# A change to a kernel

A Trainium2 kernel in raw Bass. Each change is traced through the code before it is run; then its result is given, and at the end why.

## The inputs

From the reference program:

~~~python
D_MODEL = 1024
BATCH = 1
SEQ = 256
DEPTH = 2
N_A = DEPTH // 2
N_B = DEPTH - N_A
M_HEADS = 4
M_DQK = 128
M_DV = D_MODEL // M_HEADS
M_CHUNK = 64
M_SPLITS = [M_HEADS * M_DQK, 2 * M_HEADS * M_DQK, 2 * M_HEADS * M_DQK + M_HEADS * M_DV,
            2 * M_HEADS * M_DQK + 2 * M_HEADS * M_DV, 2 * M_HEADS * M_DQK + 2 * M_HEADS * M_DV + M_HEADS]
M_IN = 2 * M_HEADS * M_DQK + 2 * M_HEADS * M_DV + 2 * M_HEADS
A_HEADS = 8
A_DH = D_MODEL // A_HEADS
ROT_DIM = A_DH // 4
ROPE_THETA = 500000.0
MOBA_BLOCK = 256
MOBA_TOPK = 3
Q_BLOCK = 128
D_FF = 2816
CONV_W = 3
EPS = 1e-6
D_CONV = 512
CONV_WIDTH = 31
N_HEADS = 8
D_HEAD_OUT = 64
D_ATTN = N_HEADS * D_HEAD_OUT
D_MIX = D_CONV + D_ATTN
Q_LORA = 256
KV_LORA = 128
N_IDX_HEADS = 8
D_IDX = 64
TOPK_MAX = 256
N_BUCKETS = 32
MAX_DISTANCE = 128
SPLIT_SIZES = (D_CONV, D_CONV, D_CONV, Q_LORA, KV_LORA, D_IDX, N_IDX_HEADS, D_ATTN)
D_IN_PROJ = sum(SPLIT_SIZES)
_drawn_inputs = setup_inputs
def setup_inputs(seed=0):
    out = dict(first_inputs(seed))
    for name, value in second_inputs(seed + 1).items():
        if name != "x":
            out[name + "_2"] = value
    return out
def setup_inputs(seed=0):
    import zlib
    import numpy as np
    out = dict(_drawn_inputs(seed))
    spreads = {}
    factors = {'kv_norm': 3.752,
     'k_norm': 4.663,
     'b_norm': 5.331,
     'b_q_norm': 4.8,
     'f_conv_b': 2.697,
     'conv_b_2': 3.037,
     'conv_ln_b_2': 4.277,
     'conv_ln_g_2': 2.87,
     'q_norm_g_2': 3.891,
     'kv_norm_g_2': 4.371,
     'g_post_2': 2.717}
    for name, (base, spread) in spreads.items():
        noise = np.random.default_rng([zlib.crc32(name.encode()), seed]).standard_normal(out[name].shape)
        drawn = base * np.exp(spread * noise) if base else spread * noise
        out[name] = __import__('jax').numpy.asarray(drawn.astype(out[name].dtype))
    for name, factor in factors.items():
        out[name] = (out[name] * factor).astype(out[name].dtype)
    return out
~~~

## The kernel

This version passes the check below. Parts that the changes do not touch are left out, as marked.

~~~python
from contextlib import ExitStack
import numpy as np
import concourse.bass as bass
from concourse import mybir
F32 = mybir.dt.float32
ALU = mybir.AluOpType
ACT = mybir.ActivationFunctionType
AX = mybir.AxisListType
P = 128
T = 256
TB = T // P
D = 1024
DC = D // P
# ... lines 14 to 26 left out
IDX_ORDER = ((0, 2), (1, 3), (4, 6), (5, 7), (0, 2, 4, 6), (1, 3, 5, 7))
# ... lines 28 to 32 left out
DIAG = P + T
# ... lines 34 to 92 left out
def model(nc, I, out):
    with ExitStack() as ctx:
# ... lines 95 to 97 left out
        def S(name):
            if name not in sems:
                sems[name] = ctx.enter_context(nc.semaphore(name))
            return sems[name]
# ... lines 102 to 105 left out
        xg = sb("xg", [P, DC, T])
        sq = sb("sq", [P, DC, T])
# ... lines 108 to 118 left out
        pb = [ctx.enter_context(nc.psum_tensor(f"bank{i}", [P, 512], F32)) for i in range(8)]
        def W(a, b):
            return work[:, a:b]
        def pc(name, w, at=0):
# ... lines 123 to 126 left out
        def three(ap, n):
            return ap.rearrange("p (a b) -> p a b", a=n)
        ident = pc("ident", P)
# ... lines 130 to 149 left out
        a_kt, a_qt = three(W(2048, 4096), TB), three(W(4096, 6144), TB)
        a_v = three(W(6144, 8192), TB)
# ... lines 152 to 154 left out
        a_rot = [W(10240 + 256 * i, 10496 + 256 * i).rearrange("p (b h d) -> p b h d", b=TB, h=8)
# ... lines 156 to 169 left out
        sc_sb = [sqf[:, DIAG * i:DIAG * (i + 1)] for i in range(2)]
        p_sb = [sqf[:, DIAG * (2 + i):DIAG * (3 + i)] for i in range(2)]
        pt_sb = [sqf[:, DIAG * 4:DIAG * 5], nwt[:, 0:DIAG]]
        x_rows = three(sqf, TB)
# ... lines 174 to 176 left out
        am = fr[:, 3072:6144].rearrange("p (h t) -> p h t", h=8)
        y2 = three(fr[:, 6144:8192], DC)
# ... lines 179 to 184 stand in the diff
        wcol = fr[:, 11584:11600].rearrange("p (a b) -> p a b", a=TB)
        best = fr[:, 11600:11616].rearrange("p (a b) -> p a b", a=TB)
        widx_row = fr[:, 11616:11872]
        b_cq = three(W(0, 512), 2)
        b_kv = W(512, 768)
# ... lines 190 to 196 stand in the diff
        b_a = W(6144, 6144 + CC * (T + TAPS - 1)).rearrange("p (c t) -> p c t", c=CC)
# ... lines 198 to 204 stand in the diff
        h_tok = hT[:, :, :].rearrange("p a b -> p (a b)").rearrange("p (b n) -> p b n", b=TB)
        rstd_one = rstd[:, 0:T + 1]
        gains = [(sml[:, 148:156], sml[:, 172:180]), (sml[:, 156:164], sml[:, 164:172])]
        b_ytok = W(2048, 4096).rearrange("p (b n) -> p b n", b=TB)
        diag = three(ms[:, 0:T], TB)
# ... lines 210 to 240 left out
        for l in range(DEPTH):
            n = 32 + 16 * l
            w = I["w_in_2"][l]
            for i, c in enumerate((O_VAL, O_GATE, O_CQ)):
# ... lines 245 to 247 left out
            for i, c in enumerate((O_VAL + 256, O_GATE + 256)):
# ... lines 249 to 251 left out
            for i, c in enumerate((O_GA, O_GA + 256, O_GC, O_GC + 256)):
# ... lines 253 to 258 left out
        ring_count, before = [], []
        for n, parts in enumerate(loads):
# ... lines 261 to 264 left out
        def arrived(eng, n):
            eng.wait_ge(S(f"ring{place(n)}"), ring_count[n])
# ... lines 267 to 272 stand in the diff
        def sums_on_pe(l, i):
            return 4 + 5 * l + i + 1
# ... lines 275 to 280 left out
        def _(sp):
            def load(n):
                if before[n] is not None:
                    product(sp, before[n])
                for dst, src in loads[n]:
                    sp.dma_start(dst, src).then_inc(S(f"ring{place(n)}"), 16)
            def load_up(f, i, par, first=False):
                up = I["f_w_up"][f].rearrange("(k p) n -> p k n", p=P)
                if not first:
                    sp.wait_ge(S("up_done"), FF_STEPS * f + i - 1)
                for j, c in enumerate((i * 256, D_FF + i * 256)):
                    sp.dma_start(fring[:, par, j, :].rearrange("p (k n) -> p k n", k=8),
                                 up[:, :, bass.ds(c, 256)]).then_inc(S(f"f_up{par}"), 16)
            def load_down(f, i, par, first=False):
                down = I["f_w_down"][f].rearrange("(k p) n -> p k n", p=P)
                if not first:
                    sp.wait_ge(S("down_done"), FF_STEPS * f + i - 1)
                sp.dma_start(fring[:, par, 2, :].rearrange("p (k n) -> p k n", k=2),
                             down[:, bass.ds(2 * i, 2), :]).then_inc(S(f"f_down{par}"), 16)
            def load_ada(l, k):
                src = I["w_ada_2"][l].rearrange("(k p) n -> p k n", p=P)
                for half in range(2):
                    sp.wait_ge(S("ada_free"), 2 * (8 * l + k) + half + 1)
                    sp.dma_start(f_ada[:, half, :].unsqueeze(1),
                                 src[:, bass.ds(k, 1), 1536 * half:1536 * half + 1536])\
                        .then_inc(S(f"ada{half}"), 16)
            def ffn_loads(f):
                sp.wait_ge(S("up_done"), FF_STEPS * f + 1)
                load_up(f, 2, FF_STEPS * f % 2)
                with sp.Fori(0, 4) as j:
# ... lines 311 to 315 left out
            sp.wait_ge(S("x_in"), 32)
            for n in range(RING):
                if n == 2:
                    sp.wait_ge(S("param_in"), 16 * len(PIECES))
# ... lines 320 to 325 left out
            sp.wait_ge(S("rows_out"), 16)
            row = 3 * P + 1
            sp.dma_start(bass.AP(skewed, 0, [[row, P], [P * row, 8], [1, 3 * P]]),
                         bass.AP(scratch, 0, [[0, P], [3 * P, 8], [1, 3 * P]])).then_inc(S("bias_skewed"), 16)
            ffn_loads(0)
            sp.wait_ge(S("up_done"), FF_STEPS)
# ... lines 332 to 339 left out
            sp.wait_ge(S("up_done"), 2 * FF_STEPS)
            for n in range(36, 40):
                load(n)
            sp.wait_ge(S("bias_skewed"), 16)
            for dst, at, wide in ((biasT[:, :, 0:P], 2 * P - 1, P), (biasT[:, :, P:DIAG], P - 1, T)):
                sp.dma_start(dst, bass.AP(skewed, at, [[3 * P, P], [P * row, 8], [1, wide]])).then_inc(S("bias_in"), 16)
# ... lines 346 to 352 stand in the diff
                for n in (range(40, 48) if l == 0 else range(48, 64)):
                    load(n)
            sp.wait_ge(S("gains_set"), 2)
            sp.dma_start(bass.AP(gain_row, 0, [[1, P], [P, DC]]), gains[1][1],
                         allow_slow_non_contiguous=True).then_inc(S("gain_row_out"), 16)
            product(sp, 56)
            sp.wait_ge(S("gain_row_out"), 16)
            sp.dma_start(gain_all, bass.AP(gain_row, 0, [[0, P], [1, D]])).then_inc(S("gain_in"), 16)
            for b in range(TB):
                for j in range(2):
                    sp.wait_ge(S("out_ready"), 2 * b + j + 1)
                    sp.dma_start(out[0, P * b:P * (b + 1), 512 * j:512 * j + 512],
                                 h_tok[:, b, 512 * j:512 * j + 512]).then_inc(S("stored"), 16)
            sp.wait_ge(S("stored"), 64)
# ... lines 367 to 373 left out
        def _(act):
# ... lines 375 to 410 left out
            act.dma_start(ident, I["consts"][:, 0:P]).then_inc(S("ident_in"), 16)
# ... lines 412 to 443 left out
            nc.scalar.activation(cols[:, 0:512], pb[4][:, :], ACT.Copy).then_inc(S("cols_done"), 1)
# ... lines 445 to 457 left out
            for s in range(4):
# ... lines 459 to 461 left out
                for b in range(TB):
                    nc.scalar.activation(m_v[:, b, 256 * s:256 * s + 256], pb[(6 + s) % 8][:, 256 * b:256 * b + 256],
                                         ACT.Copy, scale=rcol[:, b:b + 1]).then_inc(S("m_v_out"), 1)
# ... lines 465 to 476 left out
            def numer(h):
                act.wait_ge(S("m_num_done"), h + 1)
                bank = pb[h % 2][:, :].rearrange("p (a b) -> p a b", a=2)
                nc.scalar.activation(m_num[:, 2 * h:2 * h + 2, :], bank, ACT.Copy).then_inc(S("m_num_out"), 1)
# ... lines 481 to 495 left out
            def ffn(f):
                def step(g, i, par, plain=False):
                    if not plain:
                        for c in range(2):
                            act.wait_ge(S("up_three"), 2 * (g - 1 - f) + c + 1)
                            nc.scalar.activation(f_p1[c], pb[4 + 2 * c][:, 0:P], ACT.Copy).then_inc(S("p1_out"), 1)
# ... lines 502 to 529 left out
            def rows_out(s):
                product(act, 16 + s)
                dst = (a_kt, a_qt, a_v)[s // 4]
                for b in range(TB):
                    c = 256 * (s % 4)
                    nc.scalar.activation(dst[:, b, c:c + 256], pb[banks[s]][:, 256 * b:256 * b + 256],
                                         ACT.Copy, scale=rcol[:, b:b + 1]).then_inc(S("tok_out"), 1)
# ... lines 537 to 555 left out
            for i, dst in ((0, a_kT), (1, a_qT)):
                for m in range(4):
                    act.wait_ge(S("a_turned"), 4 * i + m + 1)
                    nc.scalar.activation(dst[:, 2 * m:2 * m + 2, :],
                                         three(pb[(5, 6, 7, 0, 1, 2, 3, 4)[4 * i + m]][:, :], 2),
                                         ACT.Copy, scale=sml[:, 128 + i:129 + i]).then_inc(S("turn_out"), 1)
            def attention(a, oT, gate=None):
                for n in range(10):
                    if n < 8:
                        h = 8 * a + n
                        act.wait_ge(S("max_done"), h + 1)
                        for b, (x, y) in enumerate(((0, P), (P, DIAG))):
# ... lines 568 to 574 left out
                    if 1 <= n < 9:
                        h = 8 * a + n - 1
                        act.wait_ge(S("p_turned"), h + 1)
                        nc.scalar.activation(pt_sb[(n - 1) % 2], pb[2 + (n - 1) % 2][:, 0:DIAG], ACT.Copy)\
                            .then_inc(S("pt_out"), 1)
                    if n >= 2:
                        h = 8 * a + n - 2
                        act.wait_ge(S("o_done"), h + 1)
                        nc.scalar.activation(oT[:, n - 2, :], pb[4 + n % 2][:, 0:T], ACT.Copy)\
                            .then_inc(S("o_out"), 1)
# ... lines 585 to 588 left out
            squares(3)
            root(6, 4, 4, pb[0][:, 0:T], D)
            tables(SILU)
# ... lines 592 to 600 stand in the diff
                            ins = nc.scalar.activation(p_sb[(n - 1) % 2][:, x:y], p_sb[(n - 1) % 2][:, x:y], ACT.Copy,
                                                       scale=sml[:, at:at + 1])
                        ins.then_inc(S("p_ready"), 1)
                    if n < 8:
                        h = 8 * (1 + l) + n
                        act.wait_ge(S("max_done"), h + 1)
                        for b, (x, y) in enumerate(((0, P), (P, DIAG))):
                            at = 136 + 2 * (n % 2) + b
                            nc.scalar.activation(p_sb[n % 2][:, x:y], sc_sb[n % 2][:, x:y], ACT.Exp,
# ... lines 610 to 630 stand in the diff
                    act.wait_ge(S("h_ready"), 4 * (4 + l) + m + 1)
                    nc.scalar.activation(xr[:, 2 * m + 1, 0:T], hT[:, 2 * m + 1, :], ACT.Copy,
                                         scale=gains[l][0][:, 2 * m + 1:2 * m + 2]).then_inc(S("xr_odd"), 1)
# ... lines 634 to 636 left out
                def shift(k):
                    act.wait_ge(S("xn_done"), 8 * l + k + 1)
                    nc.scalar.activation(xg[:, k, :], xg[:, k, :], ACT.Identity, bias=mod[:, l, k:k + 1])\
# ... lines 640 to 647 left out
                def tokens_out(b):
                    act.wait_ge(S("xn_done"), 8 * DEPTH)
                    for half in range(2):
                        act.wait_ge(S("h_turned"), 4)
                        nc.scalar.activation(h_tok[:, b, 512 * half:512 * half + 512], pb[4 + 2 * b + half][:, :], ACT.Copy)\
# ... lines 653 to 671 left out
                nc.scalar.activation(b_cq, bank, ACT.Copy).then_inc(S("cq_out"), 1)
# ... lines 673 to 675 left out
                nc.scalar.activation(b_kv, pb[5][:, 0:T], ACT.Copy).then_inc(S("cq_out"), 1)
                nc.scalar.activation(b_kidx[0:64, :], pb[5][0:64, T:2 * T], ACT.Copy).then_inc(S("cq_out"), 1)
                nc.scalar.activation(widx_row[64:72, :], pb[5][64:72, T:2 * T], ACT.Copy)\
                    .then_inc(S("cq_out"), 1)
                act.wait_ge(S("cq_out"), 6 * l + 5)
                act.dma_start(b_kidx[64:P, :], b_kidx[0:64, :]).then_inc(S("kidx_in"), 16)
# ... lines 682 to 690 left out
                    tap0(2 + c)
                product(act, 38 + 16 * l)
# ... lines 693 to 700 stand in the diff
                        .then_inc(S("qi_out"), 1)
                tables(SILU)
                for r in range(6):
# ... lines 704 to 714 stand in the diff
                nc.scalar.activation(b_ysq, b_yn, ACT.Square).then_inc(S("ynsq_done"), 1)
                root(root_no(l, VAR), sums_on_pe(l, VAR), logs(l, VAR), pb[3][:, 0:T], D_CONV)
                tables(SILU)
                for c in range(CC):
                    act.wait_ge(S("z_done"), CC * l + c + 1)
                    nc.scalar.activation(b_z[:, c, :], b_z[:, c, :], ACT.Silu,
                                         bias=col("conv_ln_b_2", 4 * l + c)).then_inc(S("zs_done"), 1)
                act.wait_ge(S("gates_cp"), 2 * l + 2)
                nc.scalar.activation(y2[:, 0:4, :], y2[:, 0:4, :], ACT.Silu).then_inc(S("conv_gate"), 1)
                tables(LN_EXP)
                for b in range(TB):
                    for j in range(2):
# ... lines 727 to 734 left out
                        if l == 0:
                            nc.scalar.activation(b_ytok[:, b, 512 * j:512 * j + 512], bank, ACT.Copy)\
# ... lines 737 to 741 left out
        def _(pe):
            mm = nc.tensor.matmul
            def feat(n, bank, x, w=None, nk=DC, chunks=2, at=0, x_ready=None, last_of_slot=True):
                w = slot8(n) if w is None else w
                arrived(pe, n)
                for c in range(chunks):
                    for k in range(nk):
                        if c == 0 and x_ready is not None:
                            x_ready(k)
                        last = mm(bank[:, T * c:T * (c + 1)], w[:, k, at + P * c:at + P * (c + 1)], x[:, k, :],
                                  start=(k == 0), stop=(k == nk - 1))
                return last.then_inc(S("product"), 1) if last_of_slot else last
# ... lines 754 to 762 left out
            def ss(n, bank, src=None):
                pe.wait_ge(S("sum_done"), n)
                mm(bank, ones[:, 0:P], sq[:, 0, :] if src is None else src, start=True, stop=True).then_inc(S("ss_done"), 1)
# ... lines 766 to 780 left out
            nc.tensor.transpose(pb[7][:, 0:8], a_norm_rows, ident[0:8, 0:8]).then_inc(S("a_norm_turned"), 1)
# ... lines 782 to 835 left out
            def m_square_sum(h):
                pe.wait_ge(S("m_sqs"), h + 1)
                mm(pb[6][0:4, T:2 * T], pc("head_col", 16)[:, 4 * h:4 * h + 4], m_sqn[:, 2 * (h % 2), :],
                   start=False, stop=(h == 3), skip_group_check=True).then_inc(S("m_sums"), 1)
            m_scores(0)
            m_scores(1)
            for h in range(M_HEADS):
# ... lines 843 to 849 left out
                pt = m_pt[h % 2]
# ... lines 851 to 883 left out
            def ffn(f, nth):
# ... lines 885 to 922 left out
                def down(g, par, turn, first=False, end=False):
# ... lines 924 to 926 left out
                    for k in range(2):
                        for m in range(DC):
                            last = mm(pb[m // 2][:, T * (m % 2):T * (m % 2 + 1)], w[:, k, P * m:P * (m + 1)],
                                      f_act[:, par, T * k:T * (k + 1)],
                                      start=(first and k == 0 and m % 2 == 0), stop=(end and k == 1),
                                      skip_group_check=True)
# ... lines 933 to 955 left out
            def attention(a, q, k, v, between=None):
                for n in range(10):
                    if between is not None and n == 0:
                        between(n)
                    if n < 8:
                        h = 8 * a + n
                        if n >= 2:
                            pe.wait_ge(S("max_done"), h - 1)
# ... lines 964 to 969 left out
                    if 1 <= n < 9:
                        h = 8 * a + n - 1
                        pe.wait_ge(S("p_ready"), h + 1)
                        if n >= 3:
                            pe.wait_ge(S("pt_out"), h - 1)
# ... lines 975 to 978 left out
                    if n >= 2:
                        h = 8 * a + n - 2
                        pe.wait_ge(S("pt_out"), h + 1)
                        if n >= 4:
                            pe.wait_ge(S("o_out"), h - 1)
                        pt = pt_sb[n % 2]
                        bank = pb[4 + n % 2]
                        mm(bank[:, 0:T], v(0, n - 2), pt[:, 0:T], start=True, stop=False)
                        mm(bank[:, P:T], v(1, n - 2), pt[:, T:DIAG], start=False, stop=True)\
                            .then_inc(S("o_done"), 1)
# ... lines 989 to 1018 left out
            def values(n):
                if n < 8:
                    i, b, half = n // 4, n // 2 % 2, n % 2
# ... lines 1022 to 1026 left out
                    for k in range(4 * half, 4 * half + 4):
                        last = mm(pb[6 + i][:, T * b:T * (b + 1)], xg[:, k, P * b:P * (b + 1)],
                                  slot8(26 + i)[:, k, :], start=(k == 0), stop=(k == DC - 1),
                                  skip_group_check=True)
# ... lines 1031 to 1037 left out
            for m in range(4):
                if m == 0:
                    pe.wait_ge(S("o_out"), 8)
# ... lines 1041 to 1043 left out
            def layer(l):
# ... lines 1045 to 1050 left out
                def glu(load, i, between):
                    x, wide = (xr, T + 1) if i == 0 else (xg, T)
                    arrived(pe, load)
                    for c in range(2):
# ... lines 1055 to 1075 left out
                        for k in range(DC):
                            if i == 0 and c == 0 and k == 4:
                                between()
                            last = mm(pb[1 + 2 * c][:, 0:wide], slot8(load + 1)[:, k, P * c:P * (c + 1)], x[:, k, :],
                                      start=(k == 0), stop=(k == DC - 1))
                        last.then_inc(S("gate_half" if c == 0 else "product"), 1)
                def kv_sum():
                    pe.wait_ge(S("cq_out"), 6 * l + 6)
                    pe.wait_ge(S("cqn_done"), l + 1)
                    mm(pb[6][:, 0:T], ones[:, 0:P], sq[:, 2, :], start=True, stop=True).then_inc(S("ss_done"), 1)
                    for b in range(TB):
                        last = nc.tensor.transpose(pb[4][:, 8 * b:8 * b + 8], widx_row[64:72, P * b:P * (b + 1)],
                                                   ident[64:72, 64:72])
# ... lines 1089 to 1094 left out
                feat(n + 2, pb[4], xg, x_ready=lambda k: pe.wait_ge(S("xs_done"), 8 * l + k + 1))
                arrived(pe, n + 3)
                for at, wide in ((0, P), (P, 72)):
                    for k in range(DC):
                        last = mm(pb[5][0:wide, 2 * at:2 * at + T], slot8(n + 3)[:, k, at:at + wide], xg[:, k, :],
# ... lines 1100 to 1109 left out
                for m, bank in enumerate((7, 0, 1, 2)):
                    if m in (1, 3):
                        pe.wait_ge(S("glu_done"), 4 * l + 3 + m // 2)
# ... lines 1113 to 1148 stand in the diff
                        arrived(pe, n + 9)
# ... lines 1150 to 1156 stand in the diff
                    if i % 4 == 3:
                        last.then_inc(S("product"), 1)
                def mix(j, b, k0, k1):
                    bank = pb[MIX_BANK[j][b]]
                    for m in range(2):
                        load = n + 12 + 2 * j + m
                        if k0 == 4 and b == 0:
                            arrived(pe, load)
                        for k in range(k0, k1):
                            last = mm(bank[:, T * m:T * (m + 1)], y2[:, k, P * b:P * (b + 1)],
                                      slot8(load)[:, k, :], start=(m == 0 and k == 4),
                                      stop=(k == 3), skip_group_check=True)
                        if k0 <= 2 and k1 == 4 and b == 1:
                            last.then_inc(S("product"), 1)
                    if k1 == 4 and b == 0:
                        last.then_inc(S("mix_done"), 1)
                conv_gates(0)
                conv_gates(1)
                for i in range(10):
                    if i < 8:
                        h = 8 * (1 + l) + i
                        if i >= 2:
                            pe.wait_ge(S("max_done"), h - 1)
                        bank = pb[i % 2]
                        mm(bank[:, 0:P], b_qT[:, i, 0:P], b_kvn[:, 0:P], start=True, stop=True)
                        mm(bank[:, P:DIAG], b_qT[:, i, P:T], b_kvn, start=True, stop=True)\
                            .then_inc(S("scores_done"), 1)
                    if i < 6:
# ... lines 1185 to 1230 stand in the diff
                mix(1, 1, 7, 8)
                w_pw2 = slot(n + 11).rearrange("p (k n) -> p k n", k=CC)
                feat(n + 11, pb[0], b_z, w=w_pw2, nk=CC, at=0, last_of_slot=False,
                     x_ready=lambda k: pe.wait_ge(S("zs_done"), CC * l + k + 1)).then_inc(S("pw2_first"), 1)
                feat(n + 11, pb[1], b_z, w=w_pw2, nk=CC, at=256)
                pe.wait_ge(S("y2_conv"), 2 * l + 1)
                mix(0, 0, 0, 2)
                pe.wait_ge(S("y2_conv"), 2 * l + 2)
                mix(0, 0, 2, 4)
                mix(1, 0, 0, 4)
                mix(0, 1, 0, 4)
                mix(1, 1, 0, 2)
                def turn_back(b):
                    pe.wait_ge(S("out_cp"), 2 * b + 2)
                    pe.wait_ge(S("diag_done"), b + 1)
                    for m in range(4):
                        for c in range(2):
                            at = 256 * m + P * c
                            last = mm(pb[m][:, T * c + P * b:T * c + P * b + P], b_ytok[:, b, at:at + P],
# ... lines 1250 to 1254 left out
                mix(1, 1, 2, 4)
# ... lines 1256 to 1260 left out
        def _(dve):
# ... lines 1262 to 1293 left out
            def fold_pairs(sem, base):
# ... lines 1295 to 1297 left out
                v.tensor_tensor(sq[:, 0, :], sq[:, 0, :], sq[:, 1, :], ALU.add).then_inc(S("sum_done"), 1)
# ... lines 1299 to 1353 left out
            def m_decay(h):
# ... lines 1355 to 1360 left out
                v.tensor_tensor(e[:, T:DIAG], src[:, P:T], pc("mask_st", P), ALU.add).then_inc(S("m_tmp"), 1)
# ... lines 1362 to 1438 left out
            def ffn(f, nth, nn):
# ... lines 1440 to 1477 left out
                def step(g, i, par, ada=None, plain=False, turn=None):
# ... lines 1479 to 1504 left out
                    if ada is not None:
                        for half in range(2):
                            dve.wait_ge(S(f"ada{half}"), ada + 16 * 8 * f)
# ... lines 1508 to 1511 left out
                            dve.wait_ge(S("ada_free"), ada_turn(g, half))
# ... lines 1513 to 1590 left out
            def attention(a, scale, added, between=None):
                for n in range(9):
                    if n < 8:
# ... lines 1594 to 1602 left out
                        ins.then_inc(S("max_done"), 1)
# ... lines 1604 to 1622 left out
            def layer(l):
# ... lines 1624 to 1634 left out
                def taps(channels, rounds):
                    for _ in range(rounds):
                        for c in channels:
                            tap = done_taps[c] = done_taps[c] + 1
                            if tap == 1:
                                dve.wait_ge(S("conv0_done"), CC * l + c + 1)
                            else:
                                after(marks[c])
                            marks[c] = link(v.scalar_tensor_tensor(
                                b_y[:, c, :], b_a[:, c, tap:tap + T], col("conv_w_2", 124 * l + 4 * tap + c),
                                b_y[:, c, :], ALU.mult, ALU.add))
# ... lines 1646 to 1664 left out
                normed(2, DC)
                if l == 0:
                    modulation(1, 4, 6)
# ... lines 1668 to 1677 stand in the diff
                for c in range(2):
                    ins = v.scalar_tensor_tensor(b_cqn[:, c, :], b_cq[:, c, :], col("q_norm_g_2", 2 * l + c), rbc,
                                                 ALU.mult, ALU.mult)
                ins.then_inc(S("cqn_done"), 1)
                taps((0, 1), 7)
# ... lines 1683 to 1685 left out
                v.scalar_tensor_tensor(b_kvn, b_kv, col("kv_norm_g_2", l), rstd[:, T:2 * T],
                                       ALU.mult, ALU.mult).then_inc(S("kvn_done"), 1)
                dve.wait_ge(S("wcol_turned"), l + 1)
# ... lines 1689 to 1699 stand in the diff
                    wide = P * (b + 1)
                    acc = ts[:, P:DIAG] if b else ts[:, 0:P]
                    dve.wait_ge(S("relu_done"), 6 * l + r + 1)
                    for i, h in enumerate(heads):
# ... lines 1704 to 1706 left out
                        elif r in (0, 4):
                            prev = pc("mask_top", DIAG)[:, P:DIAG] if b else pc("mask_top", P)
                        else:
                            dve.wait_ge(S("relu_read"), 6 * l + r)
                        ins = v.scalar_tensor_tensor(acc, relu[r % 2][:, wide * i:wide * (i + 1)],
                                                     wcol[:, b, h:h + 1], prev, ALU.mult, ALU.add)
                        if i < len(heads) - 1:
# ... lines 1714 to 1717 left out
                for _ in range(TOPK // 8):
                    m = [link(v.max(best[:, b, :], ts[:, P * b:DIAG if b else P])) for b in range(TB)]
                    for b in range(TB):
                        after(m[b])
                        x = ts[:, P:DIAG] if b else ts[:, 0:P]
# ... lines 1723 to 1725 left out
                def masked_bias(m):
                    if l == 0 and m == 0:
# ... lines 1728 to 1739 stand in the diff
                        dve.wait_ge(S("exp_done"), 2 * (8 * (1 + l) + n_head))
                        at = 140 + 2 * ((n_head - 1) % 2)
                        v.reciprocal(sml[:, at + 4:at + 6], sml[:, at:at + 2]).then_inc(S("recip_done"), 1)
                    if n_head < 8:
                        h = 8 * (1 + l) + n_head
                        dve.wait_ge(S("am_done"), 4 * l + n_head // 2 + 1)
                        dve.wait_ge(S("scores_done"), h + 1)
                        if n_head >= 2:
                            dve.wait_ge(S("exp_done"), 2 * (h - 1))
                        x, at = sc_sb[n_head % 2], 136 + 2 * (n_head % 2)
                        for b, (lo, hi) in enumerate(((0, P), (P, DIAG))):
                            ins = v.tensor_tensor_reduce(x[:, lo:hi], pb[n_head % 2][:, lo:hi], am[:, n_head, lo:hi],
                                                         -KV_LORA ** -0.5, 3.4e38, ALU.add, ALU.min,
                                                         sml[:, at + b:at + b + 1])
                        ins.then_inc(S("max_done"), 1)
                    if n_head < 8 and n_head % 2 == 0 and n_head < 6:
# ... lines 1756 to 1778 stand in the diff
                newton(root_no(l, VAR), ms[:, 0:T], rbc, nwt[:, 0:T])
                for c in range(CC):
# ... lines 1781 to 1783 left out
                for m in range(2):
# ... lines 1785 to 1788 left out
                    x = y2[:, 2 * m:2 * m + 2, :]
# ... lines 1790 to 1797 left out
                for b in range(TB):
# ... lines 1799 to 1811 left out
                    if l == 0:
                        v.tensor_scalar(diag[:, b, :], ident, y, None, ALU.mult).then_inc(S("diag_done"), 1)
# ... lines 1814 to 1851 left out
~~~

## The check

Each version is built for the chip and then run in the instruction-level simulator with its race detector on. The run must end, and the outputs must be finite and agree with the reference within bounds. A version can fail by a data race, a semaphore race, a deadlock, NaN or inf, wrong values, a read of memory that it has not written, or a refusal by the build. The simulator fills memory that was never written with NaN and refuses most reads of bytes that still belong to an earlier tile.

## Change 1, to the kernel above

~~~diff
--- before.py
+++ after.py
@@ -179,6 +179,7 @@
         small_w = fr[:, 8192:9792]
         w_qidx = small_w[:, 64:1088].rearrange("p (k n) -> p k n", k=2)
         w_uv = small_w[:, 1088:1600].rearrange("p (h n) -> p h n", h=8)
+        w_uv_all = small_w[:, 1088:1600]
         kmask = fr[:, 9792:9792 + DIAG]
         ts = fr[:, 10176:10176 + DIAG]
         relu = [fr[:, 10560 + 512 * i:11072 + 512 * i] for i in range(2)]
@@ -190,7 +191,6 @@
         b_kidx = W(768, 1024)
         b_cqn = three(W(1024, 1536), 2)
         b_kvn = W(1536, 1792)
-        b_kvt = three(W(1792, 2048), TB)
         b_qT = three(W(2048, 4096), 8)
         b_qi = three(W(4096, 5120), 4)
         b_yn = three(W(5120, 6144), CC)
@@ -198,7 +198,7 @@
         b_y = three(W(7300, 8324), CC)
         b_z = three(W(8324, 9348), CC)
         b_sg = three(W(9348, 9860), 2)
-        b_oT = three(W(10240, 12288), 8)
+        b_vals = three(W(10240, 11264), TB)
         b_ysq = three(W(0, 1024), CC)
         xr = W(9864, 9864 + DC * (T + 1)).rearrange("p (k t) -> p k t", k=DC)
         b_gv = W(4096, 4096 + 4 * (T + 1)).rearrange("p (a t) -> p a t", a=4)
@@ -267,6 +267,9 @@
         def product(eng, n):
             eng.wait_ge(S("product"), n + 1)
         MIX_BANK = ((6, 7), (4, 5))
+        IDX_BANK = (7, 0, 1, 2, 4, 6)
+        VAL_BANK = (5, 3)
+        O_BANK = (4, 5, 4, 0)
         X, CQ, KV, MEAN, VAR, OUT = range(6)
         def sums(l, i):
             return 4 + 4 * l + (0, 1, None, 2, 3)[i] + 1
@@ -346,7 +349,7 @@
             sp.wait_ge(S("down_done"), 2 * FF_STEPS)
             for l in range(DEPTH):
                 if l > 0:
-                    sp.wait_ge(S("uv_done"), 3 * l)
+                    sp.wait_ge(S("vals_done"), 2 * l)
                 sp.dma_start(w_qidx, I["w_qidx_2"][l].rearrange("(k p) n -> p k n", p=P))\
                     .then_inc(S("small_in"), 16)
                 sp.dma_start(w_uv, I["w_uv_2"][l].rearrange("h p n -> p h n")).then_inc(S("small_in"), 16)
@@ -592,9 +595,8 @@
             ffn(1)
             def attend(l):
                 tables(LN_EXP)
-                for n in range(10):
-                    if 1 <= n < 9:
-                        h = 8 * (1 + l) + n - 1
+                for n in range(9):
+                    if n >= 1:
                         act.wait_ge(S("recip_done"), 8 * l + n)
                         for b, (x, y) in enumerate(((0, P), (P, DIAG))):
                             at = 144 + 2 * ((n - 1) % 2) + b
@@ -610,21 +612,16 @@
                                                  scale=-1.0, bias=sml[:, at:at + 1],
                                                  accum_out=sml[:, at + 4:at + 5])\
                                 .then_inc(S("exp_done"), 1)
-                    if n in (3, 7):
+                    if n in (3, 6):
                         m = n // 4
                         product(act, 41 + 16 * l + m)
                         nc.scalar.activation(y2[:, 2 * m:2 * m + 2, :], three(pb[7 - m][:, :], 2), ACT.Copy)\
                             .then_inc(S("gates_cp"), 1)
-                    if 1 <= n < 9:
+                    if n >= 1:
                         h = 8 * (1 + l) + n - 1
                         act.wait_ge(S("p_turned"), h + 1)
                         nc.scalar.activation(pt_sb[(n - 1) % 2], pb[2 + (n - 1) % 2][:, 0:DIAG], ACT.Copy)\
                             .then_inc(S("pt_out"), 1)
-                    if n >= 2:
-                        h = 8 * (1 + l) + n - 2
-                        act.wait_ge(S("o_done"), h + 1)
-                        nc.scalar.activation(b_oT[:, n - 2, :], pb[4 + n % 2][:, 0:T], ACT.Copy)\
-                            .then_inc(S("o_out"), 1)
             def layer(l):
                 tables(LN_EXP)
                 for m in range(4):
@@ -693,8 +690,6 @@
                 for m in range(4):
                     nc.scalar.activation(b_qT[:, 2 * m:2 * m + 2, :], three(pb[(7, 0, 1, 2)[m]][:, :], 2), ACT.Copy)\
                         .then_inc(S("uq_out"), 1)
-                act.wait_ge(S("kv_turned"), l + 1)
-                nc.scalar.activation(b_kvt, three(pb[5][:, 0:T], 2), ACT.Copy).then_inc(S("kvt_out"), 1)
                 for m in range(2):
                     act.wait_ge(S("qi_proj"), 2 * l + m + 1)
                     nc.scalar.activation(b_qi[:, 2 * m:2 * m + 2, :], three(pb[4 + 2 * m][:, :], 2), ACT.Copy)\
@@ -704,11 +699,14 @@
                     act.wait_ge(S("idx_done"), 6 * l + r + 1)
                     if r >= 2 or l > 0:
                         act.wait_ge(S("relu_read"), 6 * l + r - 1)
-                    nc.scalar.activation(relu[r % 2], pb[(3, 7, 0, 1, 2, 5)[r]][:, :], ACT.Relu)\
-                        .then_inc(S("relu_done"), 1)
+                    nc.scalar.activation(relu[r % 2], pb[IDX_BANK[r]][:, :], ACT.Relu).then_inc(S("relu_done"), 1)
+                    if r in (1, 2):
+                        act.wait_ge(S("vals_done"), 2 * l + r)
+                        nc.scalar.activation(b_vals[:, r - 1, :], pb[VAL_BANK[r - 1]][:, :], ACT.Copy)\
+                            .then_inc(S("vals_out"), 1)
                 for m in range(2):
                     product(act, 39 + 16 * l + m)
-                    nc.scalar.activation(y2[:, 4 + 2 * m:6 + 2 * m, :], three(pb[4 + 2 * m][:, :], 2), ACT.Silu)\
+                    nc.scalar.activation(y2[:, 4 + 2 * m:6 + 2 * m, :], three(pb[VAL_BANK[m]][:, :], 2), ACT.Silu)\
                         .then_inc(S("gates_out"), 1)
                 attend(l)
                 act.wait_ge(S("yn_done"), l + 1)
@@ -1113,36 +1111,30 @@
                     feat(n + 6, pb[bank], b_cqn, w=w_uq, nk=2, at=256 * m, last_of_slot=(m == 3))
                 pe.wait_ge(S("wcol_done"), l + 1)
                 feat(n + 6, pb[4], b_cqn, w=w_qidx, nk=2, at=0, last_of_slot=False).then_inc(S("qi_proj"), 1)
+                feat(n + 6, pb[6], b_cqn, w=w_qidx, nk=2, at=256, last_of_slot=False)\
+                    .then_inc(S("qi_proj"), 1)
                 pe.wait_ge(S("kvn_done"), l + 1)
                 for b in range(TB):
-                    last = nc.tensor.transpose(pb[5][:, P * b:P * (b + 1)], b_kvn[:, P * b:P * (b + 1)], ident)
-                last.then_inc(S("kv_turned"), 1)
-                feat(n + 6, pb[6], b_cqn, w=w_qidx, nk=2, at=256, last_of_slot=False)\
-                    .then_inc(S("qi_proj"), 1)
+                    mm(pb[VAL_BANK[b]][:, :], b_kvn[:, P * b:P * (b + 1)], w_uv_all, start=True, stop=True)\
+                        .then_inc(S("vals_done"), 1)
                 pe.wait_ge(S("uq_out"), 4 * l + 4)
                 pe.wait_ge(S("qi_out"), 2 * l + 2)
-                pe.wait_ge(S("kvt_out"), l + 1)
                 pe.wait_ge(S("kidx_in"), 16 * (l + 1))
-                for r, heads in enumerate(IDX_ORDER):
+                for r, i in ((0, 0), (0, 1), (1, 0), (1, 1), (2, 0), (2, 1), (3, 0), (3, 1),
+                             (4, 0), (4, 1), (5, 0), (5, 1), (4, 2), (4, 3), (5, 2), (5, 3)):
                     b = 1 if r < 4 else 0
                     wide = P * (b + 1)
-                    for i, h in enumerate(heads):
-                        o = 64 * (h % 2)
-                        last = mm(pb[(3, 7, 0, 1, 2, 5)[r]][:, wide * i:wide * (i + 1)],
-                                  b_qi[o:o + 64, h // 2, P * b:P * (b + 1)], b_kidx[o:o + 64, 0:wide],
-                                  start=True, stop=True)
-                    last.then_inc(S("idx_done"), 1)
-                feat(n + 7, pb[4], xg)
-                feat(n + 8, pb[6], xg)
-                def uv(first, last_pair, bank):
-                    pe.wait_ge(S("o_out"), 8 * (1 + l) + 2 * last_pair + 2)
-                    for pair in range(first, last_pair + 1):
-                        at = T * (pair - first)
-                        for half in range(2):
-                            h = 2 * pair + half
-                            last = mm(pb[bank][64 * half:64 * half + 64, at:at + T], w_uv[:, h, :],
-                                      b_oT[:, h, :], start=True, stop=True)
-                    last.then_inc(S("uv_done"), 1)
+                    h = IDX_ORDER[r][i]
+                    o = 64 * (h % 2)
+                    last = mm(pb[IDX_BANK[r]][:, wide * i:wide * (i + 1)],
+                              b_qi[o:o + 64, h // 2, P * b:P * (b + 1)], b_kidx[o:o + 64, 0:wide],
+                              start=True, stop=True)
+                    if i == len(IDX_ORDER[r]) - 1:
+                        last.then_inc(S("idx_done"), 1)
+                pe.wait_ge(S("vals_out"), 2 * l + 1)
+                feat(n + 7, pb[VAL_BANK[0]], xg)
+                pe.wait_ge(S("vals_out"), 2 * l + 2)
+                feat(n + 8, pb[VAL_BANK[1]], xg)
                 def conv_gates(i):
                     m, c, half = i // 4, i // 2 % 2, i % 2
                     if i == 0:
@@ -1150,7 +1142,6 @@
                         pe.wait_ge(S("relu_done"), 6 * l + 6)
                     if i == 4:
                         arrived(pe, n + 10)
-                        pe.wait_ge(S("gates_out"), 2 * l + 2)
                     for k in range(4 * half, 4 * half + 4):
                         last = mm(pb[7 - m][:, T * c:T * (c + 1)], slot8(n + 9 + m)[:, k, P * c:P * (c + 1)],
                                   xg[:, k, :], start=(k == 0), stop=(k == DC - 1))
@@ -1185,46 +1176,52 @@
                         conv_gates(i + 2)
                     elif i == 6:
                         pe.wait_ge(S("gates_cp"), 2 * l + 1)
-                        uv(0, 1, 7)
+                        pe.wait_ge(S("y2_attn"), 4 * l + 1)
+                        mix(0, 1, 4, 5)
+                    elif i == 7:
+                        pe.wait_ge(S("y2_attn"), 4 * l + 2)
+                        mix(0, 1, 5, 6)
                     elif i == 8:
                         pe.wait_ge(S("gates_cp"), 2 * l + 2)
-                        pe.wait_ge(S("y2_attn"), 3 * l + 1)
                         mix(0, 0, 4, 6)
-                        pe.wait_ge(S("max_done"), 8 * (1 + l) + 7)
-                        uv(2, 2, 0)
                     elif i == 9:
+                        pe.wait_ge(S("pt_out"), 8 * (1 + l) + 7)
                         ss(sums(l, MEAN), pb[2][:, 0:T], b_ysq[:, 0, :])
-                        mix(0, 1, 4, 6)
+                        mix(1, 1, 4, 6)
                     if 1 <= i < 9:
                         h = 8 * (1 + l) + i - 1
                         pe.wait_ge(S("p_ready"), h + 1)
+                        if i == 2:
+                            pe.wait_ge(S("gates_out"), 2 * l + 2)
                         if i >= 3:
                             pe.wait_ge(S("pt_out"), h - 1)
                         bank = pb[2 + (i - 1) % 2]
                         for x in (0, P, 2 * P):
                             last = nc.tensor.transpose(bank[:, x:x + P], p_sb[(i - 1) % 2][:, x:x + P], ident)
                         last.then_inc(S("p_turned"), 1)
-                    if i >= 2:
-                        h = 8 * (1 + l) + i - 2
-                        pe.wait_ge(S("pt_out"), h + 1)
-                        if i == 2:
-                            pe.wait_ge(S("gates_out"), 2 * l + 1)
-                        if i >= 4:
-                            pe.wait_ge(S("o_out"), h - 1)
-                        pt = pt_sb[i % 2]
-                        bank = pb[4 + i % 2]
-                        mm(bank[:, 0:T], b_kvt[:, 0, :], pt[:, 0:T], start=True, stop=False)
-                        mm(bank[:, P:T], b_kvt[:, 1, :], pt[:, T:DIAG], start=False, stop=True)\
-                            .then_inc(S("o_done"), 1)
-                pe.wait_ge(S("y2_attn"), 3 * l + 2)
+                    if i % 2 and i >= 3:
+                        pair = (i - 3) // 2
+                        pe.wait_ge(S("pt_out"), 8 * (1 + l) + 2 * pair + 2)
+                        if pair == 2:
+                            pe.wait_ge(S("y2_attn"), 4 * l + 1)
+                        if pair == 3:
+                            pe.wait_ge(S("max_done"), 8 * (1 + l) + 7)
+                        bank = pb[O_BANK[pair]]
+                        for b, lo in ((0, 0), (1, P)):
+                            for half in range(2):
+                                h = 2 * pair + half
+                                pt = pt_sb[half][:, 0:T] if b == 0 else pt_sb[half][:, T:DIAG]
+                                last = mm(bank[64 * half:64 * half + 64, lo:T], b_vals[:, b, 64 * h:64 * h + 64], pt,
+                                          start=(b == 0), stop=(b == 1), skip_group_check=True)
+                        last.then_inc(S("o_done"), 1)
+                pe.wait_ge(S("y2_attn"), 4 * l + 3)
                 mix(0, 0, 6, 7)
                 mix(0, 1, 6, 7)
-                pe.wait_ge(S("max_done"), 8 * (1 + l) + 8)
-                uv(3, 3, 1)
-                mix(1, 0, 4, 7)
+                mix(1, 0, 4, 6)
                 ss(sums(l, VAR), pb[3][:, 0:T], b_ysq[:, 0, :])
-                mix(1, 1, 4, 7)
-                pe.wait_ge(S("y2_attn"), 3 * l + 3)
+                mix(1, 0, 6, 7)
+                mix(1, 1, 6, 7)
+                pe.wait_ge(S("y2_attn"), 4 * l + 4)
                 mix(0, 0, 7, 8)
                 mix(0, 1, 7, 8)
                 mix(1, 0, 7, 8)
@@ -1668,10 +1665,10 @@
                     layer_gains(1)
                 taps((0,), 4)
                 glu_raw(1)
-                taps((0, 1), 8)
+                taps((0, 1), 6)
                 dve.wait_ge(S("cq_out"), 6 * l + 1)
                 v.tensor_tensor(sq[:, 1, :], sq[:, 1, :], sq[:, 0, :], ALU.add).then_inc(S("sum_done"), 1)
-                taps((0, 1), 5)
+                taps((0, 1), 7)
                 mean_square(logs(l, CQ), pb[6][:, 0:T], ms[:, 0:T], 256)
                 newton(root_no(l, CQ), ms[:, 0:T], rbc, nwt[:, 0:T])
                 dve.wait_ge(S("cq_out"), 6 * l + 2)
@@ -1689,11 +1686,13 @@
                 v.tensor_scalar(wcol, pb[4][:, 0:16].rearrange("p (a b) -> p a b", a=TB),
                                 IDX_HEADS ** -0.5 * D_IDX ** -0.5, None, ALU.mult).then_inc(S("wcol_done"), 1)
                 glu(2)
-                taps((0, 1, 2), 6)
-                taps((1, 2), 1)
+                taps((0, 1, 2), 4)
+                taps((0, 2), 2)
+                taps((1, 2), 2)
                 glu(3)
-                taps((1, 2, 3), 3)
-                taps((2, 3), 8)
+                taps((1, 3), 4)
+                taps((2, 3), 7)
+                taps((3,), 3)
                 dve.wait_ge(S("wcol_done"), l + 1)
                 for r, heads in enumerate(IDX_ORDER):
                     b = 1 if r < 4 else 0
@@ -1728,12 +1727,11 @@
                         dve.wait_ge(S("bias_in"), 32)
                     v.tensor_tensor(am[:, 2 * m:2 * m + 2, :], biasT[:, 2 * m:2 * m + 2, :],
                                     kmask.unsqueeze(1).broadcast_to([P, 2, DIAG]), ALU.add).then_inc(S("am_done"), 1)
-                def gate_attention(a, b, bank):
+                def gate_attention(pair):
                     dve.wait_ge(S("gates_out"), 2 * l + 2)
-                    dve.wait_ge(S("uv_done"), 3 * l + (1, None, 2, 3)[a])
-                    x = y2[:, 4 + a:4 + b, :]
-                    v.tensor_tensor(x, x, pb[bank][:, 0:T * (b - a)].rearrange("p (a t) -> p a t", t=T), ALU.mult)\
-                        .then_inc(S("y2_attn"), 1)
+                    dve.wait_ge(S("o_done"), 8 + 4 * l + pair + 1)
+                    x = y2[:, 4 + pair, :]
+                    v.tensor_tensor(x, x, pb[O_BANK[pair]][:, 0:T], ALU.mult).then_inc(S("y2_attn"), 1)
                 masked_bias(0)
                 for n_head in range(9):
                     if n_head >= 1:
@@ -1756,23 +1754,26 @@
                         masked_bias(n_head // 2 + 1)
                     if n_head < 5:
                         taps((2, 3), 2)
-                    elif n_head < 7:
-                        taps((2, 3), 1)
-                        taps((3,), 3)
+                        if n_head == 4:
+                            gate_attention(0)
+                    elif n_head == 5:
+                        taps((2, 3), 3)
+                    elif n_head == 6:
+                        gate_attention(1)
+                        taps((2, 3), 2)
                     elif n_head == 7:
-                        gate_attention(0, 2, 7)
                         taps((3,), 1)
                         after(marks[3])
                         then(v.tensor_tensor(b_ysq[:, 0:2, :], b_y[:, 0:2, :], b_y[:, 2:4, :], ALU.add))
-                        v.tensor_tensor(b_ysq[:, 0, :], b_ysq[:, 0, :], b_ysq[:, 1, :], ALU.add)\
-                            .then_inc(S("sum_done"), 1)
-                gate_attention(2, 3, 0)
+                v.tensor_tensor(b_ysq[:, 0, :], b_ysq[:, 0, :], b_ysq[:, 1, :], ALU.add)\
+                    .then_inc(S("sum_done"), 1)
+                gate_attention(2)
                 assert done_taps == [TAPS - 1] * CC
-                gate_attention(3, 4, 1)
                 dve.wait_ge(S("ss_done"), sums_on_pe(l, MEAN))
                 mean = pb[2][:, 0:T].unsqueeze(1).broadcast_to([P, CC, T])
                 v.scalar_tensor_tensor(b_yn, mean, -1.0 / D_CONV, b_y, ALU.mult, ALU.add)\
                     .then_inc(S("yn_done"), 1)
+                gate_attention(3)
                 dve.wait_ge(S("ynsq_done"), l + 1)
                 fold(b_ysq, 4, "sum_done")
                 mean_square(logs(l, VAR), pb[3][:, 0:T], ms[:, 0:T], D_CONV)
~~~

### Trace

1. Hunks in order.
 - Views: `w_uv_all` (flat w_uv) is added, `b_kvt` goes, and `b_oT` is replaced by `b_vals` at work 10240:11264.
 - Tables: `IDX_BANK`, `VAL_BANK` (5,3) and `O_BANK` (4,5,4,0) are added.
 - sp: the layer 1 small loads wait `vals_done` >= 2 instead of `uv_done`.
 - ACT `attend`: 9 trips, gate copies at n 3 and 6, and the `o_done` wait with the `b_oT` copy removed.
 - ACT layer: the `b_kvt` copy is removed, `b_vals` copies are added, and gates are read from banks 5 and 3.
 - PE: value matmuls, index order, `conv_gates` loses a wait, mix calls move, and paired output matmuls run at i = 3,5,7,9.
 - DVE: taps are re-split, `gate_attention(pair)` is per pair, and the mean fold moves.

2. Are the values right in shape and layout? `mm(pb[VAL_BANK[b]][:, :], b_kvn[:, P*b:...], w_uv_all)` gives [128 tokens, 512], one full bank, with column 64h+n for head h. `b_vals[:, b, 64*h:64*h+64]` as lhsT against keys×queries `pt` gives [64, queries]. Block 0 covers 0:T and block 1 covers P:T with `pt_sb[half][:, T:DIAG]`, as the old pair of matmuls did. The algebra holds.

3. Has `w_uv` arrived? The small_in wait is on a left-out line. `w_qidx` is read just before, and both DMAs add to the same semaphore, so a sound wait for the first must cover 32 per layer. Reloading it in layer 1 waits for `vals_done` 2, and both `w_qidx` products now precede the value matmuls on PE. The Trainium skill's TensorE page says matmuls start and complete in program order, so that reload is ordered.

4. Banks 5 and 3 before the value matmuls: bank 5's ACT readers end with `cq_out` 6l+6, waited in `kv_sum`. Bank 3 belonged to glu, and PE waited `glu_done` 4l+4 at m=3 of the uq loop. `b_vals` overlaps `xr` (9864:11920), whose PE readers precede `vals_done`.

5. Index rounds: (4,3) comes before (5,2), (5,3), so `idx_done` rises for r = 0..5 in order. Banks 7,0,1,2 were freed by `uq_out`, and 4,6 by `qi_out`. Each bank takes heads of one parity, hence one row tile. The order is sound.

6. Tap totals.
 - Channel 0: 4+6+7+7+4+2 = 30.
 - Channel 1: 6+7+7+4+2+4 = 30.
 - Channel 2: 4+2+2+7, then 10+3+2 = 30.
 - Channel 3: 4+7+3, then 10+3+2+1 = 30.
 
 The assertion is met.

7. Output banks: pair 0 uses bank 4 (after `relu_done` 6), and pair 1 bank 5 (after `gates_out` 2l+2 at i=2). Pair 2 reuses bank 4 after `y2_attn` 4l+1, and pair 3 uses bank 0 after `max_done` of head 6. Bank 3's first transpose, at i=2, has the `gates_out` wait. The two halves lie in different quadrants, so their `start` flags do not clear each other.

8. Removed block: ACT's `act.wait_ge(S("o_done"), h + 1)` for head n-2. In the old loop the wait at trip n preceded the pt write at trip n+1 into the same slot. What now keeps `pt_sb[(n-1) % 2]` from being overwritten too early?
 - PE i=3: scores of head 3, then transposes of head 2, `p_turned` to 8(1+l)+3. Only after that does it wait `pt_out` >= 8(1+l)+2 and issue pair 0, reading `pt_sb[0]` (head 0) and `pt_sb[1]` (head 1).
 - ACT n=3: `recip_done`, scaling, `p_ready`, exps, gate copy, then `act.wait_ge(S("p_turned"), h + 1)` with h+1 = 8(1+l)+3, then the Copy of head 2 into `pt_sb[0]`.

 The increment that releases ACT is on a transpose before pair 0's matmuls, so the write and the reads of `pt_sb[0]` are released together.

9. Could another wait of trip 3 order them? `recip_done` and `max_done` come from DVE, which waits for `scores_done` of head 3 (PE i=3, earlier than the pair). Product 41 comes from `conv_gates(3)`, issued in trip i=1. Each of these is satisfied before pair 0. Pair 0's `o_done` is now waited only by DVE, in `gate_attention(0)` at n_head 4. ACT n=3 needs nothing from that. The slot is unprotected.

10. Middle and last trips: n=4 writes `pt_sb[1]` after `p_turned` of head 3, issued after pair 0, so it is ordered. n=5 writes head 4 into slot 0 beside pair 1, and n=7 writes head 6 beside pair 2: the same gap. n=8 is ordered by PE i=8 following pair 2. Even heads 2, 4 and 6 race, in both layers.

11. Mix weights: `if k0 == 4 and b == 0: arrived(pe, load)`. The first mix was `mix(0, 0, 4, 6)`, and it is now `mix(0, 1, 4, 5)` at i=6 with b=1. No `arrived` runs for loads n+12, n+13 before `slot8(load)` is read, since `mix(0, 0, 4, 6)` waits only at i=8. At i=9 `mix(1, 1, 4, 6)` likewise precedes `mix(1, 0, 4, 6)`, so loads n+14, n+15 are unwaited. The Trainium skill's DMA page says data is known to have landed only at the full semaphore count. No printed wait on PE covers these loads earlier: a second unordered pair, DMA write against PE read.

12. Deadlock? PE i=6 needs `y2_attn` 4l+1 from DVE n_head 4, which needs pair 0 (i=3). i=7 needs 4l+2 from n_head 6, which needs pair 1 (i=5) and scores of head 6 (i=6). i=9 needs the mean fold, after DVE trip 8, which needs only the exps. ACT n=6 needs product 42 from `conv_gates(7)` at i=5. `gate_attention(3)` needs i=9, and PE waits for it only after the loop. No cycle appears.

13. Weighing: nothing refuses the build and no cycle was found. The earliest fault is the unordered ACT write of `pt_sb[0]` against PE's pair 0 reads at trip 3 of layer 0, present on every schedule as missing order. The unwaited mix weights follow at trip 6. Wrong values could result, but the race detector should speak first: a data race is forecast.

Verdict before the run: it fails with a data race (chance of passing: 3 in 100).

### Result

The version failed with a data race.

~~~text
RaceCondition: Single-core race (core 0)
WRITE(sq) without proper synchronization with prior op READ(sq) which is PE instruction #2489, but this WRITE is only synchronized with PE instructions through #2486.
Prior Instruction I-3523 :  PE Matmult out=[dt.float32@bank4_set+128:[[512, 64], [1, 128]]] in=[dt.float32@sq_set+1792:[[2048, 128], [1, 128]], dt.float32@work_set+10752:[[12288, 128], [1, 64]]] start_tensor_calc=False stop_tensor_calc=True tile_size=(128, 64) tile_position=(0, 0) 
Current Instruction I-1246 : ACT Activation wait:S[p_turned]>=11 out=[dt.float32@sq_set+1536:[[2048, 128], [1, 384]]] in=[dt.float32@bank2_set:[[512, 128], [1, 384]], 0, 1, 0] func=ActivationFunctionType.Copy  update:S[pt_out]++1
~~~

## Trying a fix

Step 8 found it: `p_turned` >= 11 is layer 0, n=3, writing head 2 to `pt_sb[0]` (sq 1536). #2489 is pair 0's third matmul, reading sq+1792 and `b_vals` at work+10752; #2486 is the last transpose. Step 11's unwaited mix loads are mended too.

~~~diff
--- before.py
+++ after.py
@@ -621,4 +621,6 @@
                         h = 8 * (1 + l) + n - 1
                         act.wait_ge(S("p_turned"), h + 1)
+                        if n >= 3:
+                            act.wait_ge(S("o_done"), 8 + 4 * l + (n - 1) // 2)
                         nc.scalar.activation(pt_sb[(n - 1) % 2], pb[2 + (n - 1) % 2][:, 0:DIAG], ACT.Copy)\
                             .then_inc(S("pt_out"), 1)
@@ -1152,5 +1154,5 @@
                     for m in range(2):
                         load = n + 12 + 2 * j + m
-                        if k0 == 4 and b == 0:
+                        if k0 == 4 and b == 1:
                             arrived(pe, load)
                         for k in range(k0, k1):
~~~

ACT waits `o_done` 8+4l+1, +1, +2, +2, +3, +3 at n=3 to 8, covering the pair that read the slot. Pair 0 needs only heads 0 and 1 copied, and later pairs follow alike, so no cycle appears. `mix(0, 1, 4, 5)` and `mix(1, 1, 4, 6)` now wait for their loads; no product comes between the new and old wait places. A hidden fault in left-out lines remains the main risk. Chance of passing: 80 in 100.

The patched version passed the check.

The pass bears out the missing order between ACT's copy and PE's reads; it was not run on a chip. The patch cures it and gives up the overlap of that copy with the pair's matmuls. The `arrived` hunk is not proven, since no run tested it alone. Of ACT's copies pair 0 needs only those of heads 0 and 1, but that alone does not exclude a cycle: its matmuls also follow trip 3's `p_ready` wait, which ACT serves before its new `o_done` wait, and pairs 2 and 3 add `y2_attn` and `max_done` waits.

## Why change 1 failed

The deciding rule is the code's semaphore order: PE and ACT are independent engines, and a semaphore raised by an instruction before the reads says nothing of the reads. Before the change, ACT's `o_done` wait at trip n preceded the slot's next write at trip n+1. On a chip the result could be wrong, because ACT may overwrite probabilities that PE still streams.

The trace in hindsight. The forecast was right. Steps 8 and 9 decided it. The run stopped in layer 0 at head 2, so heads 4 and 6 and layer 1 were not shown failing. Step 11's second fault was not reached either; the patched version waits for those loads at their first use. That step relied on no left-out PE line waiting for them, and step 3 rested on a left-out `small_in` wait. The pass supports the tap totals, whose lines are unchanged in it, and the absence of a cycle, since the patched version has more waits and still ends.

To carry over. When a change drops a writer's wait for a reader's completion, or moves the reads later, check for each buffer slot's next write that some remaining wait orders it after the slot's last read. An increment on an instruction issued before that read does not.
